# A change to a kernel

A Trainium2 kernel in Tile. Each change is traced through the code before it is run; then its result is given, and at the end why.

## The inputs

From the reference program:

~~~python
D_MODEL = 2048
BATCH = 1
SEQ = 512
DEPTH = 1
MEM_LEN = 256
ML_HEADS = 4
ML_QK = 256
ML_V = 512
ML_CHUNK = 64
CONV_W = 4
ML_QK_W = ML_HEADS * ML_QK
ML_V_W = ML_HEADS * ML_V
FOX_HEADS = 16
FOX_HD = 128
FOX_W = FOX_HEADS * FOX_HD
Q_BLOCK = 128
X_HEADS = 4
X_HD = D_MODEL // X_HEADS
PEER_HEADS = 8
N_KEYS = 128
N_EXPERTS = N_KEYS * N_KEYS
PEER_DK = 256
PEER_TOPK = 16
PEER_TOK_BLOCK = 128
LN_EPS = 1e-5
DN_ALPHA = (2 * DEPTH) ** 0.25
DN_BETA = (8 * DEPTH) ** -0.25
SPLIT_SIZES = (ML_QK_W, ML_QK_W, ML_V_W, ML_V_W, ML_HEADS, ML_HEADS,
               FOX_W, FOX_W, FOX_W, FOX_HEADS, D_MODEL, D_MODEL)
IN_PROJ_W = sum(SPLIT_SIZES)
kernel_name = 'hybrid_mlstm_fox_peer_deepnorm'
F32 = jnp.float32
_drawn_inputs = setup_inputs
def setup_inputs(seed: int = 0) -> dict:
    key = jax.random.key(seed)
    ks = jax.random.split(key, 24)
    nrm = lambda k, shape, s: jax.random.normal(k, shape, F32) * s
    dinv = D_MODEL ** -0.5
    gate_b = jnp.stack([nrm(ks[5], (DEPTH, ML_HEADS), 0.1),
                        jnp.linspace(3.0, 6.0, ML_HEADS)[None, :] + nrm(ks[6], (DEPTH, ML_HEADS), 0.1)], axis=1)
    return {
        'x': jax.random.normal(ks[0], (BATCH, SEQ, D_MODEL), F32),
        'mem': jax.random.normal(ks[1], (BATCH, MEM_LEN, D_MODEL), F32),
        'w_in': nrm(ks[2], (DEPTH, D_MODEL, IN_PROJ_W), dinv),
        'ml_conv_w': nrm(ks[3], (DEPTH, CONV_W, 2 * ML_QK_W), CONV_W ** -0.5),
        'ml_conv_b': nrm(ks[4], (DEPTH, 2 * ML_QK_W), 0.02),
        'ml_gate_b': gate_b,
        'ml_norm_w': 1.0 + nrm(ks[7], (DEPTH, ML_V_W), 0.02),
        'fox_f_b': jnp.linspace(1.0, 4.0, FOX_HEADS)[None, :] + nrm(ks[8], (DEPTH, FOX_HEADS), 0.1),
        'w_branch_ml': nrm(ks[9], (DEPTH, ML_V_W, D_MODEL), ML_V_W ** -0.5 * DN_BETA),
        'w_branch_fox': nrm(ks[10], (DEPTH, FOX_W, D_MODEL), FOX_W ** -0.5 * DN_BETA),
        'w_out': nrm(ks[11], (DEPTH, D_MODEL, D_MODEL), dinv * DN_BETA),
        'w_xq': nrm(ks[12], (DEPTH, D_MODEL, D_MODEL), dinv),
        'w_xkv': nrm(ks[13], (DEPTH, D_MODEL, 2 * D_MODEL), dinv),
        'w_xo': nrm(ks[14], (DEPTH, D_MODEL, D_MODEL), dinv * DN_BETA),
        'peer_wq': nrm(ks[15], (DEPTH, D_MODEL, PEER_HEADS * PEER_DK), dinv),
        'peer_sub_keys': nrm(ks[16], (DEPTH, PEER_HEADS, 2, N_KEYS, PEER_DK // 2), (PEER_DK // 2) ** -0.5),
        'peer_u': nrm(ks[17], (DEPTH, N_EXPERTS, D_MODEL), dinv),
        'peer_v': nrm(ks[18], (DEPTH, N_EXPERTS, D_MODEL), DN_BETA * PEER_HEADS ** -0.5),
        'ln_w': 1.0 + nrm(ks[19], (DEPTH, 3, D_MODEL), 0.02),
        'ln_b': nrm(ks[20], (DEPTH, 3, D_MODEL), 0.02),
    }
def setup_inputs(seed=0):
    import zlib
    import numpy as np
    out = dict(_drawn_inputs(seed))
    spreads = {}
    factors = {'ml_conv_b': 8.0, 'ml_norm_w': 8.0}
    for name, (base, spread) in spreads.items():
        noise = np.random.default_rng([zlib.crc32(name.encode()), seed]).standard_normal(out[name].shape)
        drawn = base * np.exp(spread * noise) if base else spread * noise
        out[name] = __import__('jax').numpy.asarray(drawn.astype(out[name].dtype))
    for name, factor in factors.items():
        out[name] = (out[name] * factor).astype(out[name].dtype)
    return out
~~~

## The kernel

This version passes the check below. Parts that the changes do not touch are left out, as marked.

~~~python
import math
from contextlib import ExitStack
import numpy as np
import concourse.bass as bass
import concourse.tile as tile
from concourse import mybir
from concourse.masks import make_identity
F32 = mybir.dt.float32
F32R = mybir.dt.float32r
BF16 = mybir.dt.bfloat16
I32 = mybir.dt.int32
U32 = mybir.dt.uint32
# ... lines 13 to 16 left out
DRAM = bass.MemoryType.DRAM
P = 128
S = 512
D = 2048
NK = D // P
MEM = 256
H = 256
HB = H // P
# ... lines 25 to 27 left out
X_H, X_D = 4, 512
PH, PKEYS, TOPK = 8, 128, 16
NEG = -1.0e30
ALPHA = 2.0 ** 0.25
EPS = 1e-5
QH, KH, VH, OH = 0, 1024, 2048, 4096
# ... lines 34 to 42 stand in the diff
    nc = tc.nc
    NC_ = PKEYS
    with ExitStack() as ctx:
        cp = ctx.enter_context(tc.tile_pool(name="const", bufs=1))
        dp = ctx.enter_context(tc.tile_pool(name="scratch", bufs=1, space=DRAM))
        ps = ctx.enter_context(tc.tile_pool(name="ps", bufs=1, space=PSUM))
        wp = ctx.enter_context(tc.tile_pool(name="w", bufs=1))
        cnt, turn = [0], [0]
        def nm(s):
            cnt[0] += 1
            return f"{s}_{cnt[0]}"
        def pool(name, side=None):
            return tc.tile_pool(name=name, bufs=1, reuse_waits="tile", side=side)
# ... lines 56 to 62 left out
        def pair(pool, tag, bufs, n=512):
            h = pool.tile([P, n], F32R, tag=tag, bufs=bufs, name=nm(tag + "h"))
            l = pool.tile([P, n], F32R, tag=tag, bufs=bufs, name=nm(tag + "l"))
            return h, l
        def parts(a, b, n):
            return [(a[:, i:i + n], b[:, i:i + n]) for i in range(0, 512, n)]
        def drain(g):
            for _ in g:
                pass
        def mix(a, b, n):
            live = True
            for i, _ in enumerate(a):
                if live and i % n == n - 1:
                    live = next(b, 0) is None
# ... lines 77 to 101 left out
        def const_in(name, shape):
            t = cp.tile(shape, F32, tag=name, name="c_" + name)
            nc.gpsimd.dma_start(t, I[name])
            return t
        gbias = const_in("gate_b", [68, 1])
        convw = const_in("conv_w", [P, 16, 4])
        convb = const_in("conv_b", [P, 16])
        normw = const_in("norm_w", [P, 16])
        lnwT = const_in("ln_wT", [P, 3, 16])
        lnbT = const_in("ln_bT", [P, 3, 16])
        cols = cp.tile([P, 2, TB, 4], F32, tag="cols", name="cols")
        ei = [cp.tile([P, P], I32, tag=f"ei{t}", name=f"ei{t}") for t in range(2)]
        gg = [cp.tile([P, P], F32, tag=f"gg{t}", name=f"gg{t}") for t in range(2)]
        ticks = []
        raws = {"n": 0, "pools": [wp], "bufs": (2, 2)}
        def split(hi, lo, src):
            nc.scalar.copy(hi, src)
# ... lines 119 to 126 stand in the diff
        def split_w(raw, i, cost, hold=None):
            ring["n"] += 1
            p = ring["pools"][ring["n"] % len(ring["pools"])]
            hi = p.tile([P, 1024], F32R, tag="whi", bufs=2, name=nm("whi"))
            lo = p.tile([P, 1024], F32R, tag="wlo", bufs=2, name=nm("wlo"))
            src = raw[:, i * 1024:(i + 1) * 1024]
            c = nc.scalar.copy(hi, src)
            if hold is not None:
                after(c, hold)
            s = nc.vector.tensor_sub(lo, src, hi.bitcast(F32))
            for f in ticks:
                f(s, cost)
# ... lines 139 to 141 left out
        def group_ws(src, X, nb, evac):
            src = aps(src)
            n = nb * P
            per = 2 if nb == 2 else 1
            banks = [mm_bank() for _ in range(4 // per)]
            last = 4 * len(src) - 1
            first = {}
            def mm(s, w, x, start=False, stop=False):
                o = banks[s // per][:, (s % per) * n:(s % per + 1) * n]
                i = nc.tensor.matmul(o, w, x, start=start and s % per == 0, stop=stop and s % per == per - 1)
                if s not in first:
                    first[s] = i
                    if s % per:
                        after(i, first[s - 1])
            for kt, ap in enumerate(src):
                raw = load_raw(ap)
                for half in range(2):
                    wh, wl = split_w(raw, half, nb)
                    for kk in range(2):
                        k = 4 * kt + 2 * half + kk
                        xh, xl = X[k]
                        for s in range(4):
                            c = slice(kk * 512 + s * P, kk * 512 + (s + 1) * P)
                            mm(s, wh[:, c], xh, start=k == 0)
                            mm(s, wh[:, c], xl)
                    for kk in range(2):
                        k = 4 * kt + 2 * half + kk
                        xh, xl = X[k]
                        for s in range(4):
                            c = slice(kk * 512 + s * P, kk * 512 + (s + 1) * P)
                            mm(s, wl[:, c], xh, stop=k == last)
                if kt < len(src) - 1:
                    yield
            for b in range(4 // per):
                evac(b, banks[b][:, :per * n])
            yield
        def group_as(src, X, nb, evac):
            src = aps(src)
            banks = [mm_bank() for _ in range(nb)]
            last = 4 * len(src) - 1
            for kt, ap in enumerate(src):
                raw = load_raw(ap)
                for half in range(2):
                    wh, wl = split_w(raw, half, nb)
                    for kk in range(2):
                        k = 4 * kt + 2 * half + kk
                        xh, xl = X[k]
# ... lines 189 to 193 left out
                    for kk in range(2):
                        k = 4 * kt + 2 * half + kk
                        xh, xl = X[k]
# ... lines 197 to 200 left out
                if kt < len(src) - 1:
                    yield
            for t in range(nb):
                evac(t, banks[t])
            yield
# ... lines 206 to 210 left out
        def rstd(o, var, t):
            v, w = t
            nc.vector.tensor_scalar(v, var, EPS, None, op0=ALU.add)
            nc.scalar.activation(w, v, AF.Sqrt)
            nc.vector.reciprocal(w, w)
            nc.vector.tensor_mul(v, v, w)
            nc.vector.tensor_mul(v, v, w)
            nc.vector.tensor_scalar(v, v, -0.5, 1.5, op0=ALU.mult, op1=ALU.add)
            nc.vector.tensor_mul(o, v, w)
# ... lines 220 to 225 stand in the diff
        fxv = dp.tile([4, P, 512], F32, tag="fxv", name="fxv")
        Ad = dp.tile([2, 4, P, 4, 2, MEM], F32, tag="Ad", name="Ad")
        Bd = dp.tile([4, 2, P, 4, 512], F32, tag="Bd", name="Bd")
        x2d = dp.tile([TB, P, 4, 512], F32, tag="x2d", name="x2d")
        gd = dp.tile([P, H // 64, NC_, 64], F32, tag="gd", name="gd")
        gad = dp.tile([NC_ // 2, P, 2 * H], F32, tag="gad", name="gad")
        wi = I["w_in"]
        r0s = ExitStack()
        r0 = r0s.enter_context(pool("r0"))
        def pr0():
            return pair(r0, "Z", 24)
        X0 = []
        def gates_stage(gp):
            gw = gp.tile([P, 16, 68], F32, tag="graw", name="gw")
            nc.scalar.dma_start(gw, I["gate_w"])
            gwh = gp.tile([P, 16, 68], F32R, tag="gwh", name="gwh")
            gwl = gp.tile([P, 16, 68], F32R, tag="gwl", name="gwl")
            split(gwh, gwl, gw)
# ... lines 244 to 248 left out
            raw = load_raw(I["x0T"])
            for q in range(4):
                a, b = pr0()
                split(a, b, raw[:, q * 512:(q + 1) * 512])
                X0.extend(parts(a, b, P))
            for k in range(NK):
                gate_mm(pa[:68, 0:P], k, *X0[k])
            for i in range(4):
                raw = load_raw(I["x1T"][i], 1536)
                for q in range(4):
                    a, b = pair(gp, "gx", 4, 384)
                    split(a, b, raw[:, q * 384:(q + 1) * 384])
                    gate_mm(pa[:68, P:], 4 * i + q, a, b)
            def gt(n):
                return gp.tile([36, S], F32, tag=n, name="g_" + n)
            z, a, e, u, F, gi, M, m = (gt(n) for n in ("z", "a", "e", "u", "F", "gi", "M", "m"))
            nc.scalar.activation(z, pa[:36, :], AF.Identity, bias=gbias[0:36, 0:1])
            nc.scalar.activation(gi[32:36], pa[64:68, :], AF.Identity, bias=gbias[64:68, 0:1])
            nc.vector.scalar_tensor_tensor(a, z, -1.0, z, op0=ALU.mult, op1=ALU.max)
# ... lines 268 to 279 left out
            nc.vector.tensor_tensor_scan(M[s4], gi[s4], gi[s4], 0.0, op0=ALU.max, op1=ALU.max)
            nc.vector.tensor_add(m[s4], F[s4], M[s4])
            nc.scalar.activation(m[s4], m[s4], AF.Exp, scale=-1.0)
            nc.vector.tensor_scalar(M[s4], M[s4], -1.0, None, op0=ALU.mult)
            nc.vector.tensor_scalar(F, F, -1.0, None, op0=ALU.mult)
            nc.gpsimd.dma_start(sc_ml, M[s4])
# ... lines 286 to 315 left out
        def ml0(mp, hT, m0):
            def mt(tag, bufs, n=512):
                return mp.tile([P, n], F32, tag=tag, bufs=bufs, name=nm(tag))
# ... lines 319 to 371 left out
            for g in range(4):
                box = {}
                def ev_g(t, b, box=box):
                    box["g"] = r0.tile([P, 512], F32, tag="Z", bufs=24, name=nm("m0"))
                    nc.scalar.activation(box["g"], b, AF.Sigmoid)
# ... lines 377 to 381 left out
        def fx0(fp, yT, m0, G):
            def ft(tag, bufs, n=512):
                return fp.tile([P, n], F32, tag=tag, bufs=bufs, name=nm(tag))
            for qd in range(4):
# ... lines 386 to 401 left out
                yield from group_as(wi[16 + 3 * qd], X0, 1, ev_q)
                yield from group_as(wi[17 + 3 * qd], X0, 1, ev_k)
# ... lines 404 to 406 left out
                yield from group_as(wi[18 + 3 * qd], X0, 1, ev_v)
                bank = sm_bank()
                j = None
                for s in range(4):
                    sl = slice(s * P, (s + 1) * P)
                    i = nc.tensor.matmul(bank[:, sl], box["q"][:, sl], box["k"][:, sl], start=True, stop=False)
                    if j is not None:
# ... lines 414 to 420 left out
                nc.vector.tensor_reduce(out=st[:, 0:4], in_=pv, axis=AX.X, op=ALU.max, negate=True)
# ... lines 422 to 425 left out
                nc.vector.tensor_tensor(pv, pv, st[:, 8:12].unsqueeze(2).to_broadcast([P, 4, P]), op=ALU.mult)
# ... lines 427 to 432 left out
                a, l = pr0()
                split(a, l, bank)
                yT.extend(parts(a, l, P))
            sg = []
            def ev_g(t, b):
                sg.append(ft("sg", 4))
                nc.scalar.activation(sg[-1], b, AF.Sigmoid)
            for g in range(4):
                yield from group_as(wi[28 + g], X0, 1, ev_g)
            def ev_b(t, b):
                g = len(G) // 4
                nc.vector.tensor_mul(sg[g], sg[g], b)
                nc.vector.tensor_add(sg[g], sg[g], m0[g])
                bank = turn4(sg[g])
                a, l = pr0()
                split(a, l, bank)
                G.extend(parts(a, l, P))
            for g in range(4):
                yield from group_as(I["w_br_fx"][g], yT, 1, ev_b)
        def ml1(mp, X, hpool, hT):
# ... lines 453 to 458 stand in the diff
                    j = 8 * (s // 2) + 2 * h + s % 2
                    t = mt("pre", 3, n + 4)
                    nc.vector.tensor_copy(t[:, 1:4], tail[:, j])
                    nc.scalar.copy(t[:, 4:], b)
                    q = mt("qk", 6, n)
                    conv(q, t, j)
                    nc.scalar.activation(q, q, AF.Silu)
                    qk[s] = q
                vt, ot = {}, {}
                def ev_v(t, b, vt=vt):
                    vt[1 + t] = mt("v", 4)
                    nc.scalar.copy(vt[1 + t], b)
                def ev_o(t, b, ot=ot):
                    ot[t] = mt("o", 3)
                    nc.scalar.activation(ot[t], b, AF.Sigmoid)
                yield from group_ws(wi[3 * h], X, 3, ev_qk)
                yield from group_as(wi[3 * h + 1], X, 3, ev_v)
                kp, vt[0] = mt("kp", 1, 256), mt("vp", 1)
                nc.sync.dma_start(kp, mlk[h])
                nc.sync.dma_start(vt[0], mlv[h])
                nM = mt("nM", 1, n)
                nc.sync.dma_start(nM, sc_ml[h, P:].partition_broadcast(P))
                pts = []
                for sb in range(TB):
                    q0 = max(sb - 1, 0) * P
                    bank = sm_bank()
                    for c in range(2):
                        w = kp[:, c * P:(c + 1) * P] if sb == 0 else qk[2 + c][:, q0:q0 + P]
                        nc.tensor.matmul(bank[:, :n - q0], w, qk[c][:, q0:], start=c == 0, stop=c == 1)
                    p = mt("p", 4, n)
                    decay(p[:, :n - q0], bank[:, :n - q0], nM[:, q0:], sb, h, sb > 0)
                    pts.append((p, q0))
                yield from group_as(wi[3 * h + 2], X, 3, ev_o)
# ... lines 492 to 500 left out
                nc.vector.scalar_tensor_tensor(dn, dn, -1.0, dn, op0=ALU.mult, op1=ALU.max)
# ... lines 502 to 506 left out
                for c in range(4):
                    bank = sm_bank()
                    for t in range(3):
                        nc.tensor.transpose(bank[:, t * P:(t + 1) * P], ot[t][:, c * P:(c + 1) * P], ident)
                    j = h * 4 + c
                    a, b = hpool()
                    nc.scalar.activation(a, bank[:, :n], AF.Copy, scale=normw[:, j:j + 1])
                    nc.vector.scalar_tensor_tensor(b, bank[:, :n], normw[:, j:j + 1], a.bitcast(F32),
# ... lines 515 to 528 stand in the diff
            with pool("fxa", side="right") as fp:
                def ft(tag, bufs, n=512):
                    return fp.tile([P, n], F32, tag=tag, bufs=bufs, name=nm(tag))
                def fox_head(h, q, k, kp, vs, off):
                    nF = ft("nF", 2)
                    nc.sync.dma_start(nF, sc_fx[h].partition_broadcast(P))
                    pr = []
                    for t in range(3):
# ... lines 537 to 548 left out
                        nc.vector.tensor_scalar(st[:, 1:2], st[:, 0:1], -1.0, None, op0=ALU.mult)
                        nc.scalar.activation(p, p, AF.Exp, bias=st[:, 1:2], accum_out=st[:, 2:3])
                        nc.vector.reciprocal(st[:, 3:4], st[:, 2:3])
                        nc.vector.tensor_scalar(p, p, st[:, 3:4], None, op0=ALU.mult)
# ... lines 553 to 571 left out
                    split(a, l, bank[:, :n])
                    yT.append((a, l))
                for qd in range(4):
# ... lines 575 to 584 left out
                    yield from group_ws(wi[16 + 3 * qd], X, 3, ev_q)
                    yield from group_ws(wi[17 + 3 * qd], X, 3, ev_k)
# ... lines 587 to 589 left out
                    yield from group_as(wi[18 + 3 * qd], X, 3, ev_v)
                    for s in range(4):
                        fox_head(4 * qd + s, qs[s], ks[s], kp[:, s * P:(s + 1) * P], vs, s * FX_D)
            with pool("fxg", side="right") as fp:
                sgf = []
                def ev_g(s, b):
                    t = fp.tile([P, n], F32, tag="sg", bufs=16, name=nm("sg"))
                    nc.scalar.activation(t, b, AF.Sigmoid)
                    sgf.append(t)
# ... lines 599 to 611 left out
        class Ends:
# ... lines 613 to 615 left out
            def t(self, tag, bufs, n=512):
                return self.xp.tile([P, n], F32, tag=tag, bufs=bufs, name=nm(tag))
            def residual(self, X_, W, first):
                nb, r = self.nb, self.r
                self.sts = self.xp.tile([P, 2, 32], F32, tag="sts", bufs=3, name=nm("rst"))
                for g in range(4):
                    def ev(t, b, g=g):
                        if first:
                            xr = self.t("row", 2)
                            rows = slice((self.b0 + t) * P, (self.b0 + t + 1) * P)
                            self.ld.dma_start(xr, I["x"][rows, g * 512:(g + 1) * 512])
                            r[t][g] = self.rp.tile([P, 512], F32, tag="r", bufs=4 * nb, name=nm("r"))
                        else:
                            xr = r[t][g]
                        nc.vector.scalar_tensor_tensor(r[t][g], xr, ALPHA, b, op0=ALU.mult, op1=ALU.add)
                        nc.vector.bn_stats(self.sts[:, t, 6 * g:6 * g + 6], r[t][g])
                    yield from group_as(W[g], X_, nb, ev)
            def norm(self, i, o, alloc, dst):
# ... lines 634 to 678 left out
            def attend(self, X1, alloc, PT):
                nb = self.nb
                for hp in range(2):
                    got = {}
                    def ev(t, bank, got=got):
                        p = self.t("p", 2)
                        st = self.xp.tile([P, 6], F32, tag="xst", bufs=4, name=nm("xst"))
                        bv = bank.rearrange("p (h m) -> p h m", h=2)
                        nc.vector.tensor_reduce(out=st[:, 0:2], in_=bv, axis=AX.X, op=ALU.max, negate=True)
                        for h in range(2):
                            sl = slice(h * MEM, (h + 1) * MEM)
                            nc.scalar.activation(p[:, sl], bank[:, sl], AF.Exp, bias=st[:, h:h + 1],
                                                 accum_out=st[:, 2 + h:3 + h])
                        nc.vector.reciprocal(st[:, 4:6], st[:, 2:4])
                        for h in range(2):
                            sl = slice(h * MEM, (h + 1) * MEM)
                            if self.b0:
                                nc.scalar.activation(p[:, sl], p[:, sl], AF.Copy, scale=st[:, 4 + h:5 + h])
                            else:
                                nc.vector.tensor_scalar(p[:, sl], p[:, sl], st[:, 4 + h:5 + h], None, op0=ALU.mult)
                        got[t] = p
                    yield from group_as([Ad[hp, i].rearrange("p a b c -> p (a b c)") for i in range(4)], X1, nb, ev)
                    cpb, w = 4 // nb, nb * P
                    for b in range(nb):
                        bank = sm_bank()
                        for c in range(cpb):
                            s = cpb * b + c
                            for t in range(nb):
                                nc.tensor.transpose(bank[:, c * w + t * P:c * w + (t + 1) * P],
                                                    got[t][:, s * P:(s + 1) * P], ident)
                        a, l = alloc()
                        split(a, l, bank)
                        PT.extend(parts(a, l, w))
        Bv = [[Bd[g, i].rearrange("p a c -> p (a c)") for i in range(2)] for g in range(4)]
        def mem_stage(xp, MT):
            for h in range(X_H):
                KT = []
                def ev_k(b, bank, KT=KT):
                    a, l = pair(xp, "kv", 8)
                    nc.scalar.activation(a, bank, AF.Copy, scale=X_D ** -0.5)
                    nc.vector.scalar_tensor_tensor(l, bank, X_D ** -0.5, a.bitcast(F32),
                                                   op0=ALU.mult, op1=ALU.subtract)
                    KT.extend(parts(a, l, MEM))
                yield from group_ws(I["w_xkv"][h], MT, 2, ev_k)
                for g in range(4):
                    def ev_a(b, bank, g=g, h=h):
                        t = xp.tile([P, 512], F32, tag="mo", bufs=3, name=nm("mo"))
                        nc.scalar.copy(t, bank)
                        nc.gpsimd.dma_start(Ad[h // 2, g, :, 2 * b:2 * b + 2, h % 2],
                                            t.rearrange("p (s c) -> p s c", s=2))
                    yield from group_ws([I["w_xqT"][g, h]], KT, 2, ev_a)
            for h in range(X_H):
                VT = []
                def ev_v(b, bank, VT=VT):
                    a, l = pair(xp, "kv", 8)
                    split(a, l, bank)
                    VT.extend(parts(a, l, MEM))
                yield from group_ws(I["w_xkv"][4 + h], MT, 2, ev_v)
                for g in range(4):
                    def ev_b(m, bank, g=g, h=h):
                        t = xp.tile([P, 512], F32, tag="mo", bufs=3, name=nm("mo"))
                        nc.scalar.copy(t, bank)
                        j = 2 * h + m
                        nc.gpsimd.dma_start(Bd[g, j // 4, :, j % 4], t)
                    yield from group_as([I["w_xo"][g, h]], VT, 2, ev_b)
        class Choice:
            def __init__(self, pl, tp, nb):
# ... lines 746 to 748 left out
                self.gates = pl.tile([P, nb, P], F32, tag="g2", name=nm("sel_g"))
# ... lines 750 to 757 left out
            def select(self, t, h0, sc):
                sel = self.sel
                def w(tag, shape, dt=F32, bufs=2):
                    return self.tp.tile([P] + list(shape), dt, tag=tag, bufs=bufs, name=nm(tag))
# ... lines 762 to 769 left out
                full = [P, 2, 16, 16]
                nc.vector.tensor_tensor(cand, vv[:, :, 0].unsqueeze(3).to_broadcast(full),
                                        vv[:, :, 1].unsqueeze(2).to_broadcast(full), op=ALU.add)
# ... lines 773 to 780 left out
                it = iota[:, 0:16].unsqueeze(1).unsqueeze(1).to_broadcast(full)
                sl = slice(h0 * 16, h0 * 16 + 32)
                for q, n in ((0, "i0"), (1, "i1")):
                    eq = w("eq", [2, 16, 16], bufs=1)
                    nc.vector.tensor_tensor(eq, pf[:, q].unsqueeze(3).to_broadcast(full), it, op=ALU.is_equal)
                    nc.vector.tensor_mul(eq, eq, ii[:, :, q].unsqueeze(2).to_broadcast(full))
                    nc.vector.tensor_reduce(out=sel[n][t][:, sl].rearrange("p (h k) -> p h k", h=2), in_=eq,
                                            axis=AX.X, op=ALU.add)
                nc.vector.tensor_tensor(sel["g"][t][:, sl].rearrange("p (h k) -> p h k", h=2), b,
                                        b[:, :, 0:1].to_broadcast([P, 2, 16]), op=ALU.subtract)
            def soften(self):
                nb = self.nb
                e = self.gates.rearrange("p t (h k) -> p (t h) k", k=16)
                sm = self.tp.tile([P, 8 * nb], F32, tag="s", bufs=2, name=nm("s"))
                nc.scalar.activation(e, e, AF.Exp)
                nc.vector.tensor_reduce(out=sm, in_=e, axis=AX.X, op=ALU.add)
                nc.vector.reciprocal(sm, sm)
                nc.vector.tensor_tensor(e, e, sm.unsqueeze(2).to_broadcast([P, 8 * nb, 16]), op=ALU.mult)
            def run(self, X2, ld):
                tp, nb = self.tp, self.nb
                for g in range(4):
                    qT = {}
                    ks = tp.tile([P, 4, P], F32, tag="keysT", bufs=2, name=nm("keysT"))
                    ld.dma_start(ks, I["keysT"][:, 4 * g:4 * g + 4])
                    def ev_q(b, bank, qT=qT):
                        t = tp.tile([P, 512], F32, tag="qT", bufs=3, name=nm("qT"))
                        nc.scalar.copy(t, bank)
                        if nb == 1:
                            u = tp.tile([P, 512], F32, tag="qT", bufs=3, name=nm("qT"))
                            nc.scalar.copy(u, turn4(t))
                            t = u
                        qT[b] = t
                    if nb == 1:
                        yield from group_as(I["peer_wq"][g], X2, 1, ev_q)
                    else:
                        yield from group_ws(I["peer_wq"][g], X2, 2, ev_q)
                    for t in range(nb):
                        bank = sm_bank()
                        for j in range(4):
                            if nb == 1:
                                w = qT[0][:, j * P:(j + 1) * P]
                            else:
                                o = (j % 2) * H + t * P
                                w = qT[j // 2][:, o:o + P]
                            nc.tensor.matmul(bank[:, j * P:(j + 1) * P], w, ks[:, j], start=True, stop=True)
                        sc = tp.tile([P, 512], F32, tag="sc", bufs=2, name=nm("sc"))
                        yield "s", nc.scalar.copy(sc, bank)
                        self.select(t, 2 * g, sc)
                self.soften()
            def indices(self, t):
                ef = self.tp.tile([P, P], F32, tag="ef", bufs=1, name=nm("ef"))
                nc.vector.scalar_tensor_tensor(ef, self.sel["i0"][0], float(PKEYS), self.sel["i1"][0],
                                               op0=ALU.mult, op1=ALU.add)
# ... lines 834 to 840 stand in the diff
            gat["n"] = gat.get("n", 0) + 1
            if "more" in gat and gat["n"] % 3 == 0:
                return gat["more"].tile([P, D], F32, tag="rows", bufs=1, name=nm(n))
            return gat["pool"].tile([P, D], F32, tag="rows", bufs=2, name=nm(n))
        def gather(table, t, k, s):
            rows = rows_tile("rows")
            i = nc.gpsimd.indirect_dma_start(out=rows, out_offset=None, in_=I[table],
# ... lines 848 to 850 left out
        def start_tok(t):
            x2l = gat["pool"].tile([P, D], F32, tag="x2l", name=nm("x2l"))
            nc.sync.dma_start(x2l, x2d[t].rearrange("p g c -> p (g c)"))
            tok[t] = {"x2l": x2l, "dots": {}}
        def job_u(t, k, s):
# ... lines 856 to 858 left out
            def use(s2):
                dots = tok[t]["dots"]
                if k % GB == 0:
                    dots[k // GB] = gat["pool"].tile([P, 2 * GB], F32, tag="dots", bufs=4, name=nm("dots"))
                d = dots[k // GB]
                if k == 0:
                    tok[t]["acc"] = gat["pool"].tile([P, D], F32, tag="acc", name=nm("gacc"))
                    nc.scalar.mul(tok[t]["acc"], tok[t]["x2l"], ALPHA)
                i = nc.vector.scalar_tensor_tensor(rows, rows, 1.0, tok[t]["x2l"], op0=ALU.mult, op1=ALU.mult,
# ... lines 868 to 873 left out
        def job_v(t, k, s):
            rows = gather("peer_v", t, k, s)
            def use(s2):
                d = tok[t]["dots"][k // GB]
                acc = tok[t]["acc"]
                i = nc.vector.scalar_tensor_tensor(acc, rows, d[:, GB + k % GB:GB + k % GB + 1], acc,
                                                   op0=ALU.mult, op1=ALU.add)
# ... lines 881 to 887 left out
        def fin_tail(a, st, w, b):
            nc.vector.scalar_tensor_tensor(a, a, st[:, 24:25], w, op0=ALU.subtract, op1=ALU.mult)
            nc.vector.scalar_tensor_tensor(a, a, st[:, 26:27], b, op0=ALU.mult, op1=ALU.add)
        lw = []
        def fin_load():
            del lw[:]
            for n in ("ln_w", "ln_b"):
                t = rows_tile("lw")
                nc.sync.dma_start(t, I[n][2].partition_broadcast(P))
                lw.append(t)
        def fin_gathered(t):
            acc = tok[t]["acc"]
            st = gat["pool"].tile([P, 32], F32, tag="fst", bufs=2, name=nm("fst"))
# ... lines 901 to 908 left out
        def add_jobs(t):
            lag = GB + 4
            for k in range(NC_ + lag):
                if k < NC_:
                    jobs.append((job_u, t, k))
                if k >= lag:
                    jobs.append((job_v, t, k - lag))
        def tick(s, cost):
            n = state["n"] = state["n"] + 1
# ... lines 918 to 924 stand in the diff
                state["done"] += 1
                state["later"].append((n + state["lag"], f(t, k, s)))
# ... lines 927 to 932 stand in the diff
        hT, yT, m0, G0 = [], [], [], []
        def first_block():
            with pool("ml0") as mp:
                yield from ml0(mp, hT, m0)
            with pool("fx0") as fp:
                yield from fx0(fp, yT, m0, G0)
            e["xs"] = ExitStack()
# ... lines 940 to 968 stand in the diff
            return pair(ap_, "A", 32, 384)
        X = []
        for i in range(4):
            raw = load_raw(I["x1T"][i], 1536)
            for q in range(4):
                a, b = prA()
                split(a, b, raw[:, q * 384:(q + 1) * 384])
                X.append((a, b))
        def take(g, n):
            for _ in range(n):
                next(g, 0)
        bs = ExitStack()
        hp_ = []
        def prB():
            return pair(hp_[0], "B", 32, 384)
        hT, yT, G = [], [], []
# ... lines 985 to 1003 stand in the diff
        drain(fx1(X, prB, yT, prA, G))
        bs.close()
        ring["pools"].append(ctx.enter_context(pool("w2")))
        bb = ExitStack()
        bp = bb.enter_context(pool("bB"))
        def pr1():
            return pair(bp, "B", 16)
        xs = ExitStack()
        xp = xs.enter_context(pool("xa1"))
        rs = ExitStack()
        e1 = Ends(xp, 1, 1, nc.sync, nc.scalar, rs.enter_context(pool("xr1")))
        e2 = Ends(xp, 2, 2, nc.sync, nc.scalar)
        Gb = [(h[:, :P], l[:, :P]) for h, l in G]
        Gc = [(h[:, P:], l[:, P:]) for h, l in G]
        X1b, X1c, X2b, X2, PTb, PTc = [], [], [], [], [], []
        res = e2.residual(Gc, I["w_out"], True)
        mix(e1.residual(Gb, I["w_out"], True), res, 2)
        e1.norm(0, X1b, pr1, False)
        take(res, 4)
        mix(e1.attend(X1b, pr1, PTb), res, 2)
        drain(res)
        big.close()
        cs = ExitStack()
        cpl = cs.enter_context(pool("x1c", side="right"))
        e2.norm(0, X1c, lambda: pair(cpl, "X", 16), False)
        att = e2.attend(X1c, pr1, PTc)
        mix(e1.residual(PTb, Bv, False), att, 4)
        e1.norm(1, X2b, pr1, True)
        rs.close()
        take(att, 2)
        with pool("pick1") as pp:
            c = Choice(pp, pp, 1)
            mix(c.run(X2b, nc.sync), att, 5)
            c.indices(1)
        drain(att)
        cs.close()
        fpl = ctx.enter_context(pool("x2c", side="right"))
# ... lines 1041 to 1047 stand in the diff
        bb.close()
        gap = ctx.enter_context(pool("gap"))
        gas, at = {}, [0]
        ahead = [min(NC_, max(LOOK, c + 2 * GA - 2)) for c in range(NC_)]
        spilled = {a // 2 for c in range(NC_) for a in range(ahead[c - 1] if c else 0, ahead[c])
                   if a % 2 and a - c >= 2 * GA - 2}
        abank = [None]
        def next_a(hold=None):
# ... lines 1056 to 1059 left out
            bank = abank[0][:, (c % 2) * H:(c % 2 + 1) * H]
            raw = load_raw(I["uT"][c])
            for kt in range(2):
                uh, ul = split_w(raw, kt, 2.1, hold)
                for kk in range(8):
                    k = kt * 8 + kk
                    sl = slice(kk * P, (kk + 1) * P)
                    xh, xl = X2[k]
# ... lines 1068 to 1071 left out
                for kk in range(8):
                    k = kt * 8 + kk
                    sl = slice(kk * P, (kk + 1) * P)
                    i = nc.tensor.matmul(bank, ul[:, sl], X2[k][0], start=False, stop=k == 15)
            abank[1:] = [i]
            if c % 2:
                ga = gap.tile([P, 512], F32, tag="ga", bufs=GA, name=nm("ga"))
# ... lines 1079 to 1083 left out
        pre = ExitStack()
        pp = pre.enter_context(pool("pre", side="right"))
        with pool("topk", side="right") as tp:
            c = Choice(pp, tp, 2)
            for w in c.run(X2, nc.sync):
                if w:
# ... lines 1090 to 1096 stand in the diff
        gp = gs.enter_context(pool("gbuild", side="right"))
        selT = {n: gp.tile([P, H], F32, tag=n + "T", name=n + "T") for n in ("i0", "i1", "g")}
        for t in range(HB):
            bank = o_bank()
            tt = slice(t * P, (t + 1) * P)
            for j, n in enumerate(("i0", "i1", "g")):
                nc.tensor.transpose(bank[:, j * P:(j + 1) * P], sel[n][t], ident)
            for j, n in enumerate(("i0", "i1", "g")):
                nc.vector.tensor_copy(selT[n][:, tt], bank[:, j * P:(j + 1) * P])
            for half in range(2):
                stage = [gp.tile([P, 64, 64], F32, tag="stage", bufs=3, name=nm("stage")) for _ in range(2)]
                for q in range(16):
                    ta = t * P + half * 64 + q * 4
# ... lines 1110 to 1125 stand in the diff
                        nc.scalar.copy(stage[ch][:, :, q * 4:q * 4 + 4], bv[:, ch * 64:ch * 64 + 64])
                for ch in range(2):
                    nc.scalar.dma_start(gd[:, 2 * t + half, ch * 64:ch * 64 + 64], stage[ch])
        gs.close()
        pre.close()
        mn = ctx.enter_context(pool("main"))
        gat["more"] = mn
        raws["pools"] = [wp, mn]
        acc = [mn.tile([P, D], F32, tag=f"acc{t}", name=f"acc{t}") for t in range(HB)]
        hs, gates = {}, [None]
        def stage_h(c):
            if c % 4 == 0:
                gt = mn.tile([P, H // 64, 4, 64], F32, tag="G", bufs=2, name=nm("G"))
                nc.sync.dma_start(gt, gd[:, :, c:c + 4])
                gates[0] = gt
            if c // 2 in spilled:
                ga = mn.tile([P, 512], F32, tag="gb", bufs=1, name=nm("gb"))
                nc.sync.dma_start(ga, gad[c // 2])
            else:
# ... lines 1145 to 1151 stand in the diff
        def stage_o(c0, dh, fill):
            banks = [[o_bank() for g in range(2)] for t in range(HB)]
            for jj in range(J // 2):
                raw = load_raw(I["vD"][c0 // 2 + jj, dh])
                for j in range(2):
                    c = c0 + 2 * jj + j
                    vh, vl = split_w(raw, j, 2.0)
# ... lines 1159 to 1162 left out
                    a, b = hs[c]
# ... lines 1164 to 1169 left out
                    for t in range(HB):
                        tt = slice(t * P, (t + 1) * P)
                        for g in range(2):
                            gs_ = slice(g * 512, (g + 1) * 512)
                            nc.tensor.matmul(banks[t][g], a[:, tt], vl[:, gs_], start=False, stop=c == c0 + J - 1)
                    fill(dh * J + 2 * jj + j)
            last = c0 + J == NC_
            if last and dh == 0:
                if state["done"] < len(jobs):
                    raise RuntimeError(f"{len(jobs) - state['done']} jobs left")
            if last and dh:
                while state["later"]:
                    state["later"].pop(0)[1](state["s"])
                fin_load()
            for t in range(HB):
                for g in range(2):
                    o = acc[t][:, dh * 1024 + g * 512:dh * 1024 + (g + 1) * 512]
                    if c0 == 0:
                        nc.vector.scalar_tensor_tensor(o, o, ALPHA, banks[t][g], op0=ALU.mult, op1=ALU.add)
                    else:
                        nc.vector.tensor_add(o, o, banks[t][g])
                if last:
                    if t not in fst:
                        fst[t] = mn.tile([P, 32], F32, tag="fst", bufs=2, name=nm("fst"))
# ... lines 1194 to 1206 left out
        for c0 in range(0, NC_, J):
# ... lines 1208 to 1242 left out
    gb = np.zeros((68, 1), np.float32)
# ... lines 1244 to 1265 left out
def kernel(**inputs):
# ... lines 1267 to 1269 left out
    arrays, I = {}, {}
    for name, a in layout({n: np.asarray(v) for n, v in inputs.items()}).items():
        arrays["in_" + name] = a = np.ascontiguousarray(a)
        I[name] = nc.dram_tensor("in_" + name, a.shape, mybir.dt.from_np(a.dtype), kind="ExternalInput").ap()
# ... lines 1274 to 1278 left out
~~~

## The check

Each version is built for the chip and then run in the instruction-level simulator with its race detector on. The run must end, and the outputs must be finite and agree with the reference within bounds. A version can fail by a data race, a semaphore race, a deadlock, NaN or inf, wrong values, a read of memory that it has not written, or a refusal by the build. The simulator fills memory that was never written with NaN and refuses most reads of bytes that still belong to an earlier tile. Tile gives a tile its slot at its first write; tiles of one tag take their slots in the order in which the code first writes them, while other ready work may be reordered; a deadlock over slots is found when the kernel is built. The race detector takes semaphore waits and drains, with what follows from them, as order. Queue order serves between TensorE's matmuls and transposes, except in the row-tile case below; on another engine it does not order a compute instruction's write after an earlier compute instruction's read, whatever the distance. It also counts as data races, when nothing orders them, two engines on one PSUM bank and 32-partition quadrant, reads included; two matmuls from different row tiles of one tiling mode into one bank and quadrant; and two Pool instructions in which different Q7 cores both read or both write the same 16 partitions, the cores being counted from each operand's start partition. A wait on an engine's compute instruction covers its earlier compute instructions. Most reads of SBUF or PSUM bytes last written under another tensor's name are refused, padding included.

## Change 1, to the kernel above

~~~diff
--- before.py
+++ after.py
@@ -34,9 +34,9 @@
 MLI, MLF = 6144, 6148
 FQ, FK, FV, FF = 6152, 8200, 10248, 12296
 GML, GFX = 12312, 14360
-J = 8
+J = 16
 GB = 8
-LOOK = 44
+LOOK = 60
 GA = 9
 MIX = 4
 def build(tc, I, out):
@@ -119,8 +119,11 @@
             return nc.vector.tensor_sub(lo, src, hi.bitcast(F32))
         def load_raw(src, n=2048):
             raws["n"] += 1
-            p = raws["pools"][raws["n"] % len(raws["pools"])]
-            raw = p.tile([P, 2048], F32, tag="raw", bufs=raws["bufs"][p is not wp], name=nm("raw"))
+            if jobs and state["done"] >= len(jobs) and "more" not in gat and raws["n"] % 2:
+                raw = rows_tile("raw")
+            else:
+                p = raws["pools"][raws["n"] % len(raws["pools"])]
+                raw = p.tile([P, 2048], F32, tag="raw", bufs=raws["bufs"][p is not wp], name=nm("raw"))
             nc.sync.dma_start(raw[:, :n], src)
             return raw
         ring = {"n": 0, "pools": [wp]}
@@ -220,6 +223,7 @@
         sc_ml = dp.tile([4, S], F32, tag="sc_ml", name="sc_ml")
         sc_fx = dp.tile([16, S], F32, tag="sc_fx", name="sc_fx")
         mg = dp.tile([16, P, 384], F32, tag="mg", name="mg")
+        sgd = dp.tile([16, P, 384], F32, tag="sgd", name="sgd")
         mlk = dp.tile([ML_H, P, 256], F32, tag="mlk", name="mlk")
         mlv = dp.tile([ML_H, P, 512], F32, tag="mlv", name="mlv")
         fxk = dp.tile([4, P, 512], F32, tag="fxk", name="fxk")
@@ -453,6 +457,12 @@
             n = 384
             def mt(tag, bufs, n=512):
                 return mp.tile([P, n], F32, tag=tag, bufs=bufs, name=nm(tag))
+            for g in range(4):
+                def ev_g(s, b, g=g):
+                    t = mt("qk", 6, n)
+                    nc.scalar.activation(t, b, AF.Sigmoid)
+                    nc.scalar.dma_start(sgd[g * 4 + s], t)
+                yield from group_ws(wi[12 + g], X, 3, ev_g)
             for h in range(ML_H):
                 qk = {}
                 def ev_qk(s, b, h=h, qk=qk):
@@ -515,14 +525,12 @@
                                                    op0=ALU.mult, op1=ALU.subtract)
                     hT.append((a, b))
             for g in range(4):
-                sg = {}
-                def ev_g(s, b, sg=sg):
-                    sg[s] = mt("qk", 6, n)
-                    nc.scalar.activation(sg[s], b, AF.Sigmoid)
+                sg = [mt("qk", 6, n) for _ in range(4)]
+                for q in range(4):
+                    nc.sync.dma_start(sg[q], sgd[g * 4 + q])
                 def ev_b(s, b, sg=sg, g=g):
                     nc.vector.tensor_mul(sg[s], sg[s], b)
                     nc.scalar.dma_start(mg[g * 4 + s], sg[s])
-                yield from group_ws(wi[12 + g], X, 3, ev_g)
                 yield from group_ws(I["w_br_ml"][g], hT, 3, ev_b)
         def fx1(X, ypool, yT, galloc, G):
             n = 384
@@ -834,7 +842,7 @@
                 nc.vector.tensor_copy(ei[t], ef)
                 nc.vector.tensor_copy(gg[t], self.sel["g"][0])
         jobs = []
-        state = {"done": 0, "credit": 0.0, "rate": 0.0, "later": [], "n": 0, "lag": 2}
+        state = {"done": 0, "credit": 0.0, "rate": 0.0, "later": [], "n": 0, "lag": 2, "mult": 1.0}
         gat = {}
         tok = {}
         def rows_tile(n):
@@ -918,7 +926,7 @@
             state["s"] = s
             while state["later"] and state["later"][0][0] <= n:
                 state["later"].pop(0)[1](s)
-            state["credit"] = min(state["credit"] + state["rate"] * cost, 2.0)
+            state["credit"] = min(state["credit"] + state["rate"] * cost * state["mult"], 2.0)
             while state["credit"] >= 1.0 and state["done"] < len(jobs):
                 state["credit"] -= 1.0
                 f, t, k = jobs[state["done"]]
@@ -927,6 +935,8 @@
         def set_rate(units):
             state["rate"] = (len(jobs) - state["done"]) / units
             state["credit"] = 0.0
+        ms_ = ExitStack()
+        mtp = ms_.enter_context(pool("memt", side="right"))
         wx = ExitStack()
         raws["pools"].append(wx.enter_context(pool("wx", side="right")))
         ring["pools"].append(raws["pools"][1])
@@ -940,29 +950,29 @@
             e["x"] = Ends(e["xs"].enter_context(pool("xa0")), 0, 1, nc.gpsimd, nc.gpsimd)
             yield from e["x"].residual(G0, I["w_out"], True)
         e = {}
-        with pool("memt", side="right") as tp:
-            MT = []
-            for i in range(2):
-                raw = load_raw(I["memT"][i])
-                for q in range(4):
-                    a, b = pair(tp, "M", 16)
-                    split(a, b, raw[:, q * 512:(q + 1) * 512])
-                    MT += parts(a, b, MEM)
-            with pool("mem", side="right") as xp:
-                ms = mem_stage(xp, MT)
-                for _ in range(3):
-                    next(ms)
-                with pool("gates", side="right") as gp:
-                    gates_stage(gp)
-                mix(first_block(), ms, MIX)
-                X1, X2, PT = [], [], []
-                e["x"].norm(0, X1, pr0, False)
-                for _ in range(4):
-                    next(ms, 0)
-                mix(e["x"].attend(X1, pr0, PT), ms, 1)
-                drain(ms)
+        MT = []
+        for i in range(2):
+            raw = load_raw(I["memT"][i])
+            for q in range(4):
+                a, b = pair(mtp, "M", 16)
+                split(a, b, raw[:, q * 512:(q + 1) * 512])
+                MT += parts(a, b, MEM)
+        with pool("mem", side="right") as xp:
+            ms = mem_stage(xp, MT)
+            for _ in range(3):
+                next(ms)
+            with pool("gates", side="right") as gp:
+                gates_stage(gp)
+            mix(first_block(), ms, MIX)
+            X1, X2, PT = [], [], []
+            e["x"].norm(0, X1, pr0, False)
+            for _ in range(4):
+                next(ms, 0)
+            mix(e["x"].attend(X1, pr0, PT), ms, 1)
+            drain(ms)
         wx.close()
         del raws["pools"][1:], ring["pools"][1:]
+        ms_.close()
         big = ExitStack()
         ap_ = big.enter_context(pool("bigA", side="right"))
         def prA():
@@ -985,19 +995,19 @@
         mls = ExitStack()
         ml = ml1(mls.enter_context(pool("ml1", side="right")), X, prB, hT)
         take(ml, 2)
-        drain(e["x"].residual(PT, Bv, False))
+        mix(e["x"].residual(PT, Bv, False), ml, 2)
         e["x"].norm(1, X2, pr0, True)
         e["xs"].close()
         take(ml, 2)
         with pool("pick0") as pp:
             c = Choice(pp, pp, 1)
-            mix(c.run(X2, nc.gpsimd), ml, 4)
+            mix(c.run(X2, nc.gpsimd), ml, 1)
             c.indices(0)
         r0s.close()
         gat["pool"] = ctx.enter_context(pool("gat"))
         hp_.append(bs.enter_context(pool("bigB")))
         add_jobs(0)
-        set_rate(900.0)
+        set_rate(800.0)
         ticks.append(tick)
         drain(ml)
         mls.close()
@@ -1041,7 +1051,8 @@
         while state["done"] < len(jobs):
             raise RuntimeError(f"{len(jobs) - state['done']} jobs left")
         add_jobs(1)
-        set_rate(1040.0)
+        set_rate(940.0)
+        state["mult"] = 0.5
         drain(e2.residual(PTc, Bv, False))
         e2.norm(1, X2, lambda: pair(fpl, "X", 16), True)
         xs.close()
@@ -1090,7 +1101,7 @@
                     for _ in range(3):
                         next_a(w[1])
         sel = c.sel
-        state["lag"] = 3
+        state["lag"], state["mult"] = 3, 1.0
         def o_bank():
             return mm_bank()
         gs = ExitStack()
@@ -1110,16 +1121,16 @@
                     bank = o_bank()
                     full = [P, 4, P]
                     it = iota.unsqueeze(1).to_broadcast(full)
-                    o1 = gp.tile(full, F32, tag="o1", bufs=2, name=nm("o1"))
+                    o1 = gp.tile(full, F32, tag="o1", bufs=3, name=nm("o1"))
                     nc.vector.tensor_tensor(o1, selT["i1"][:, ta:ta + 4].unsqueeze(2).to_broadcast(full), it,
                                             op=ALU.is_equal)
-                    o0 = gp.tile(full, F32, tag="o0", bufs=2, name=nm("o0"))
+                    o0 = gp.tile(full, F32, tag="o0", bufs=3, name=nm("o0"))
                     nc.vector.tensor_tensor(o0, selT["i0"][:, ta:ta + 4].unsqueeze(2).to_broadcast(full), it,
                                             op=ALU.is_equal)
                     for u in range(4):
                         hold = nc.scalar.activation(o0[:, u], o0[:, u], AF.Copy, scale=selT["g"][:, ta + u:ta + u + 1])
                         nc.tensor.matmul(bank[:, u * P:(u + 1) * P], o1[:, u], o0[:, u], start=True, stop=True)
-                    if q % 4 == 3:
+                    if q % 2:
                         next_a(hold)
                     bv = bank.rearrange("p (t c) -> p c t", t=4)
                     for ch in range(2):
@@ -1145,7 +1156,7 @@
                 ga = gas.pop(c // 2)
             gv = ga.rearrange("p (c b t) -> p c b t", c=2, t=64)
             nc.vector.tensor_mul(gv, gv, gates[0][:, :, c % 4:c % 4 + 2].rearrange("p b c t -> p c b t"))
-            a, b = pair(mn, "hp", J + 2)
+            a, b = pair(mn, "hp", J // 2 + 2)
             split(a, b, ga)
             hs[c], hs[c + 1] = parts(a, b, H)
         fst = {}
~~~

### Trace

1. The hunks, in order.
 - J goes 8 to 16 and LOOK 44 to 60.
 - `load_raw` may take a "rows" slot of the gather pool.
 - A DRAM tile `sgd` is added; `ml1` computes its sigmoid groups first and reloads them ("qk", 6 slots).
 - `state` gains "mult", which scales the credit.
 - "memt" is opened before "wx" and closed after it.
 - `ml` is mixed with the residual and, with n=1, with `c.run`; rates become 800 and 940.
 - "o1"/"o0" go from 2 to 3 slots, and `next_a` runs at `q % 2`.
 - "hp" slots go from `J + 2` to `J // 2 + 2`.

2. `sgd`: who writes before reading? `nc.scalar.dma_start(sgd[g * 4 + s], t)` covers g 0..3 and s 0..3, all 16 blocks of [P, 384]. The reads `nc.sync.dma_start(sg[q], sgd[g * 4 + q])` come after the four heads and cover the same blocks. Both name the Tile-tracked DRAM tile, so Tile puts the wait between them. The four "qk" tiles per g fit six slots: the next g reuses slots released by the `mg` stores. Closed.

3. `hp_` is empty until after pick0, and `prB` indexes `hp_[0]`. Can `ml` reach `hpool()` too early?
 - Steps taken: `take(ml, 2)` gives 2.
 - The residual over Bv (two sources a group) yields 2 × 4 = 8 times; with n=2 that gives 4.
 - Another `take` gives 2.
 - `c.run` with nb=1 yields 4 + 1 per g, 20 in all; with n=1 that gives 20. The total is 28.
 - `ml` offers 4 sigmoid groups × 4 = 16, then qk, v and o of head 0 at 4 each = 12, again 28.

 The 28th `next` stops at the last yield of `group_as(wi[3 * h + 2], X, 3, ev_o)`, and `hpool()` stands after it. The count fits exactly. Closed.

4. "memt", "wx" and "mem" on the right side: they open in that order and close as mem, wx, memt, which is still last-in first-out. `gates` closes inside mem. Closed.

5. Rates: can `jobs left` be raised in the second token block?
 - With 128 gathers for u and 128 for v, 256 jobs are spread over 940 units.
 - Residual 32 and topk 64 units. `next_a` costs 2 × 2.1 = 4.2 each, about 537 over 128 of them.
 - `stage_o` before the last dh=0 check gives about 480.
 - That is about 1113. Halving the part before gbuild (96, plus at most about 28 `next_a` at 4.2) removes at most about 107, leaving near 1000 or more, above 940.

 For the first block the extra steps moved ahead of the ticks number 28 − 9 = 19, about 114 units, and the divisor fell by 100. The remaining slack rests partly on left-out lines. No failure follows from the printed ones.

6. `load_raw` with `rows_tile("raw")`: shape [P, D] with D = 2048, so `raw[:, :n]` is in bounds. "more" is absent, so there are two slots. Could it wait on a use that is not yet traced? A job's use is traced `lag` = 2 ticks after its gather. Suppose a job is started on each of the last two ticks, n−1 and n. The next odd `load_raw` then needs the slot of the job gathered at n−1, whose use is traced at tick n+1, after the split of this very raw. Whether that use is pinned behind `s2` is in the left-out lines 868 to 873 and 881 to 887. A cycle is possible here but cannot be shown.

7. "o1"/"o0": one more slot of 4 × 128 × 4 = 2 KiB each, 4 KiB more per partition. The total of all open pools cannot be formed from the printed lines. `next_a` at odd q runs 8 × 4 = 32 times instead of 16, which matches LOOK growing by 16. `ahead` and `spilled` are computed from LOOK and GA, so they follow. Closed.

8. "hp": how many slots does one chunk hold?
 - `pair` allocates `h` and `l` under the same tag, so a pair costs two slots. "M" with 16 for 2 × 4 pairs and "A" with 32 for 16 pairs confirm that `bufs` counts tiles.
 - `stage_h(c)` makes one pair of [P, 512], and `hs[c], hs[c + 1] = parts(a, b, H)` with H = 256 serves two values of c.
 - Before: J = 8 needs 4 pairs = 8 slots, and J + 2 = 10 leaves one pair to run ahead.
 - After: J = 16 needs 8 pairs = 16 slots, and J // 2 + 2 = 10 gives five pairs.

9. Are all 8 pairs live at once? `stage_o(c0, dh, fill)` runs `for jj in range(J // 2)` and reads `a, b = hs[c]` for c = c0 .. c0+15. It runs for dh 0 and for dh 1, since `raw` holds `vD[c0 // 2 + jj, dh]` and the accumulators are written per dh. So the pair of c=0,1 is read at dh=0, jj=0 and again at dh=1, jj=0.

 Could `stage_h` instead be repeated for dh=1? It does `gas.pop(c // 2)`, which works once, and multiplies `ga` in place. It is called once per pair. The loop body after `for c0 in range(0, NC_, J)` is left out, but each `stage_o` call spans a whole J.

10. First chunk by hand. Pairs for c = 0, 2, 4, 6, 8 fill slots 0 to 9. The pair for c=10 needs the slots of c=0, released only when its dh=1 matmuls are done. The dh=0 matmuls of c=10 (jj=5) need the pair of c=10.

 Could the scheduler run the dh=1 matmuls of c=0 first? They need `vh`, `vl` from a raw of dh=1, jj=0.
 - "whi"/"wlo" have two slots in each ring pool and "raw" a few, and tiles of a tag are first written in code order.
 - The weights for dh=0, c=10 to 15 are written before those of dh=1, c=0.
 - They fill the ring and are released only by the dh=0 matmuls of c=10 onward, which lack `hs[10]`. With `ring["pools"]` at two pools the ring holds four halves, and six stand in the way.

 So pair c=10 waits on dh=1, c=0, which waits on the weights, which wait on dh=0, c=10. The cycle is closed, on every schedule. If `stage_h` for c=10 were traced even earlier, the same slots would still be wanted.

11. Weighing. Steps 2, 3, 4 and 7 close; step 5 shows no refusal, and step 6 is a possible cycle of the same kind. The certain fault is that "hp" has 10 slots for the 16 tiles a chunk holds across both dh passes. Tile gives slots at first write and finds such a cycle when the kernel is built, so a deadlock over slots is forecast.

Verdict before the run: it deadlocks (chance of passing: 4 in 100).

### Result

The version deadlocked.

~~~text
DeadlockException: Deadlock detected!
Tile gb_5619_32846 (needed by I-32847, InstDMACopy from kernel.py::1154) is waiting for a slot of tag 'gb' of pool 'main' (bufs=1); all of that tag's slots are held by gb_5608_32795.
Tile hph_5525_32325 (needed by I-32327, InstTensorCopy from kernel.py::118) is waiting for a slot of tag 'hp' of pool 'main' (bufs=10); all of that tag's slots are held by hph_5482_32095, hph_5490_32141, hph_5500_32190, hph_5508_32235, hph_5517_32281, hpl_5483_32096, hpl_5491_32142, hpl_5501_32191, hpl_5509_32236, hpl_5518_32282.
Tile G_5647_32986 (needed by I-32987, InstDMACopy from kernel.py::1150) is waiting for a slot of tag 'G' of pool 'main' (bufs=2); all of that tag's slots are held by G_5607_32793, G_5628_32892.
Tile raw_5569_32577 (needed by I-32578, InstDMACopy from kernel.py::127) is waiting for a slot of tag 'raw' of pool 'main' (bufs=2); all of that tag's slots are held by raw_5539_32407, raw_5557_32499.
Tile whi_5540_32409 (needed by I-32411, InstTensorCopy from kernel.py::136) is waiting for a slot of tag 'whi' of pool 'w2' (bufs=2); all of that tag's slots are held by whi_5523_32319, whi_5531_32363.
Tile whi_5545_32435 (needed by I-32437, InstTensorCopy from kernel.py::136) is waiting for a slot of tag 'whi' of pool 'w' (bufs=2); all of that tag's slots are held by whi_5527_32341, whi_5537_32391.
Tile raw_5576_32620 (needed by I-32621, InstDMACopy from kernel.py::127) is waiting for a slot of tag 'raw' of pool 'w' (bufs=2); all of that tag's slots are held by raw_5551_32460, raw_5563_32538.
If the tiles on a line above must be live at the same time, raise bufs= for their tag or give some of them another tag.
  line 1286, in kernel: with tile.TileContext(nc, schedule_with_timeline_sim=True) as tc:
~~~

## Trying a fix

Steps 8 to 10 found it: `hph_5525` waits while five pairs fill "hp" (bufs=10). `J = 16` needs 16 live tiles; 18 slots would bring printed tags alone to 216 KiB, above about 208 usable. `J = 8` is therefore restored, with `J + 2` keeping ten slots.

~~~diff
--- before.py
+++ after.py
@@ -35,5 +35,5 @@
 FQ, FK, FV, FF = 6152, 8200, 10248, 12296
 GML, GFX = 12312, 14360
-J = 16
+J = 8
 GB = 8
 LOOK = 60
@@ -1157,5 +1157,5 @@
             gv = ga.rearrange("p (c b t) -> p c b t", c=2, t=64)
             nc.vector.tensor_mul(gv, gv, gates[0][:, :, c % 4:c % 4 + 2].rearrange("p b c t -> p c b t"))
-            a, b = pair(mn, "hp", J // 2 + 2)
+            a, b = pair(mn, "hp", J + 2)
             split(a, b, ga)
             hs[c], hs[c + 1] = parts(a, b, H)
~~~

A chunk now holds four pairs, eight tiles, and ten slots leave one pair to run ahead; the pool keeps its size of 20 KiB for "hp". The last dh=0 check moves later, which gives the jobs more ticks. The rest of change 1 stays. Its larger `LOOK`, with more spilled tiles through the single "gb" slot, is the main new combination, and races that the deadlock hid remain possible. Chance of passing: 84 in 100.

The patched version passed the check.

The run confirms that ten "hp" slots serve `J = 8`, with `LOOK = 60` kept; the patched version was not run on a chip. The patch cures the fault for the check. It gives up the longer chunk. The `therefore` before `J = 8` claims too much: 216 KiB excludes 18 slots, and by the same count 212 KiB excludes 16, only with all else unchanged. A smaller `G` tile, fewer `ga` slots and one `raw` slot in `mn` together could give room for `J = 16`.

## Why change 1 failed

The rule that decides the case comes from the check's text: tiles of one tag are first written in code order, and a deadlock over slots is found when the kernel is built. A tag therefore needs a slot for every tile that must be live at the same time. Here the pairs of a chunk all stay live together, because the last reader of each is in the dh 1 walk of `stage_o`, after the whole dh 0 walk. Before the change, `J + 2` at `J = 8` covered the eight tiles of a chunk and one pair ahead.

On a chip. The build stops while the instructions are being ordered, so no program exists and nothing reaches a chip.

The trace in hindsight. The forecast was right. Steps 8 to 10 decided it and hold: 16 tiles against 10 slots, and four weight halves against the six for c = 10 to 15.

Step 9's "called once per pair" and step 10's "first chunk" rest on left-out call sites. The message confirms a sixth pair waiting behind five but does not print its c or chunk. Step 5's "about 28 `next_a`" also leans on left-out lines; no `jobs left` error was met before the deadlock, nor in the patched version, where the last dh=0 check comes later.

The doubt of step 6 is settled for this schedule: no `rows` tile is among the waits, and the patched version keeps `raw = rows_tile("raw")` and passes.

To carry over. When a loop bound or a slot count changes, recount how many tiles of the tag stay live until their last reader, here a second pass over the whole chunk, and count both halves of every pair.
